# Retiming of the HGRN level schedule that interleaves attention-level matmuls with the input-projection chunks

A Trainium2 kernel in raw Bass, reviewed for correctness before it was run.

## The reference

~~~python
import jax, jax.numpy as jnp
from jax import lax
import numpy as np
D_MODEL = 2048
BATCH = 1
SEQ = 256
DEPTH = 2
N_MIXERS = 2
HGRN_EXPAND = 128
HGRN_HEADS = D_MODEL // HGRN_EXPAND
HGRN_F_DIM = HGRN_HEADS * HGRN_EXPAND
HGRN_I_DIM = D_MODEL
HGRN_HEAD_I = HGRN_I_DIM // HGRN_HEADS
CHUNK = 64
CONV_WIDTH = 3
D_FF = 5632
EPS = 1e-6
N_HGRN = (DEPTH + 1) // 2
N_SC = DEPTH // 2
kernel_name = "hgrn2_shortconv_interleaved_trunk"
def rms_norm(x, w):
    x32 = x.astype(jnp.float32)
    y = x32 * lax.rsqrt(jnp.mean(x32 * x32, axis=-1, keepdims=True) + EPS)
    return (y * w.astype(jnp.float32)).astype(x.dtype)
def causal_dwconv(u, w):
    K = w.shape[0]
    T = u.shape[1]
    up = jnp.pad(u, ((0, 0), (K - 1, 0), (0, 0)))
    return sum(up[:, k:k + T] * w[k] for k in range(K))
def chunked_gated_recurrence(q, k, v, logf):
    B, T, H, dk = q.shape
    dv = v.shape[-1]
    n = T // CHUNK
    def to_chunks(a):
        return a.reshape(B, n, CHUNK, H, a.shape[-1]).transpose(1, 0, 3, 2, 4)
    causal = jnp.tril(jnp.ones((CHUNK, CHUNK), dtype=bool))
    def step(S, inp):
        qc, kc, vc, gc = inp
        b = jnp.cumsum(gc, axis=2)
        rel = b[:, :, :, None, :] - b[:, :, None, :, :]
        rel = jnp.where(causal[:, :, None], rel, -jnp.inf)
        A = jnp.einsum('bhtd,bhsd,bhtsd->bhts', qc, kc, jnp.exp(rel))
        o = jnp.einsum('bhts,bhsv->bhtv', A, vc) + jnp.einsum('bhtd,bhdv->bhtv', qc * jnp.exp(b), S)
        b_last = b[:, :, -1:, :]
        S = jnp.exp(b_last[:, :, 0, :])[..., None] * S + jnp.einsum(
            'bhsd,bhsv->bhdv', kc * jnp.exp(b_last - b), vc)
        return S, o
    S0 = jnp.zeros((B, H, dk, dv), jnp.float32)
    _, o = lax.scan(step, S0, (to_chunks(q), to_chunks(k), to_chunks(v), to_chunks(logf)))
    return o.transpose(1, 0, 3, 2, 4).reshape(B, T, H * dv)
def hgrn2_mixer(xn, w_in, lb, out_gain, w_out):
    B, T, _ = xn.shape
    proj = xn @ w_in
    q, fr, v, g = jnp.split(proj, [HGRN_F_DIM, 2 * HGRN_F_DIM, 2 * HGRN_F_DIM + HGRN_I_DIM], axis=-1)
    q = jax.nn.silu(q.astype(jnp.float32)) * (HGRN_EXPAND ** -0.5)
    f = lb + (1.0 - lb) * jax.nn.sigmoid(fr.astype(jnp.float32))
    k = 1.0 - f
    logf = jnp.log(f)
    def heads(a, d):
        return a.reshape(B, T, HGRN_HEADS, d).astype(jnp.float32)
    o = chunked_gated_recurrence(heads(q, HGRN_EXPAND), heads(k, HGRN_EXPAND),
                                 heads(v, HGRN_HEAD_I), heads(logf, HGRN_EXPAND))
    o = rms_norm(o, out_gain) * jax.nn.silu(g.astype(jnp.float32))
    return (o @ w_out.astype(jnp.float32)).astype(xn.dtype)
def short_conv_mixer(xn, w_in, conv_w, w_out):
    proj = xn @ w_in
    gb, gc, h = jnp.split(proj, 3, axis=-1)
    y = gb * causal_dwconv(gc * h, conv_w)
    return y @ w_out
def conv_glu_ffn(xn, w_up, conv_w, w_down):
    u = causal_dwconv(xn @ w_up, conv_w)
    gate, val = jnp.split(u, 2, axis=-1)
    return (jax.nn.silu(gate) * val) @ w_down
def setup_inputs(seed: int = 0) -> dict:
    key = jax.random.key(seed)
    ks = jax.random.split(key, 16)
    f32 = jnp.float32
    def w(k, shape, fan_in):
        return jax.random.normal(k, shape, f32) * (fan_in ** -0.5)
    def gain(k, shape):
        return 1.0 + 0.02 * jax.random.normal(k, shape, f32)
    return {
        "x": jax.random.normal(ks[0], (BATCH, SEQ, D_MODEL), f32),
        "norm_mix": gain(ks[1], (DEPTH, D_MODEL)),
        "norm_ffn": gain(ks[2], (DEPTH, D_MODEL)),
        "hgrn_w_in": w(ks[3], (N_HGRN, D_MODEL, 2 * HGRN_F_DIM + 2 * HGRN_I_DIM), D_MODEL),
        "hgrn_lb_table": 0.1 * jax.random.normal(ks[4], (DEPTH + 1, HGRN_F_DIM), f32),
        "hgrn_out_norm": gain(ks[5], (N_HGRN, HGRN_I_DIM)),
        "hgrn_w_out": w(ks[6], (N_HGRN, HGRN_I_DIM, D_MODEL), HGRN_I_DIM),
        "sc_w_in": w(ks[7], (N_SC, D_MODEL, 3 * D_MODEL), D_MODEL),
        "sc_conv": w(ks[8], (N_SC, CONV_WIDTH, D_MODEL), CONV_WIDTH),
        "sc_w_out": w(ks[9], (N_SC, D_MODEL, D_MODEL), D_MODEL),
        "ffn_w_up": w(ks[10], (DEPTH, D_MODEL, 2 * D_FF), D_MODEL),
        "ffn_conv": w(ks[11], (DEPTH, CONV_WIDTH, 2 * D_FF), CONV_WIDTH),
        "ffn_w_down": w(ks[12], (DEPTH, D_FF, D_MODEL), D_FF),
        "final_norm": gain(ks[13], (D_MODEL,)),
    }
def reference(x, norm_mix, norm_ffn, hgrn_w_in, hgrn_lb_table, hgrn_out_norm, hgrn_w_out,
              sc_w_in, sc_conv, sc_w_out, ffn_w_up, ffn_conv, ffn_w_down, final_norm):
    lb_all = jnp.cumsum(jax.nn.softmax(hgrn_lb_table.astype(jnp.float32), axis=0), axis=0)
    h = x
    for i in range(DEPTH):
        j = i // N_MIXERS
        xn = rms_norm(h, norm_mix[i])
        if i % N_MIXERS == 0:
            mix = hgrn2_mixer(xn, hgrn_w_in[j], lb_all[i], hgrn_out_norm[j], hgrn_w_out[j])
        else:
            mix = short_conv_mixer(xn, sc_w_in[j], sc_conv[j], sc_w_out[j])
        h = h + mix.astype(h.dtype)
        h = h + conv_glu_ffn(rms_norm(h, norm_ffn[i]), ffn_w_up[i], ffn_conv[i], ffn_w_down[i]).astype(h.dtype)
    return rms_norm(h, final_norm)
_drawn_inputs = setup_inputs
def setup_inputs(seed=0):
    import zlib
    import numpy as np
    out = dict(_drawn_inputs(seed))
    spreads = {}
    factors = {'hgrn_lb_table': 7.612, 'hgrn_out_norm': 3.49, 'final_norm': 7.726, 'norm_ffn': 5.137}
    for name, (base, spread) in spreads.items():
        noise = np.random.default_rng([zlib.crc32(name.encode()), seed]).standard_normal(out[name].shape)
        drawn = base * np.exp(spread * noise) if base else spread * noise
        out[name] = __import__('jax').numpy.asarray(drawn.astype(out[name].dtype))
    for name, factor in factors.items():
        out[name] = (out[name] * factor).astype(out[name].dtype)
    return out
~~~

## The kernel before

This version passed the check below.

Parts that the change does not touch are left out, as marked.

~~~python
from contextlib import ExitStack
import concourse.bass as bass
from concourse import mybir
F32 = mybir.dt.float32
F32R = mybir.dt.float32r
U8 = mybir.dt.uint8
ALU = mybir.AluOpType
ACT = mybir.ActivationFunctionType
P = 128
D = 2048
T = 256
FF = 5632
TAPS = 3
EPS = 1e-6
DT = D // P
FT = FF // P
HEADS = 16
TG = 4
GC = TG * P
KC = 2
KW = 4
TW = 2
GW = TW * P
RING = 4
STAGES = 2
SETS = 2
LEVELS = [1, 2, 4, 8, 16, 32, 64, 128]
HALF = P // 2
MASKS = (2 + len(LEVELS) - 1) * P
NORM_MIX, NORM_FFN, LB, OUT_NORM = 0, 2 * DT, 4 * DT, 7 * DT
SC_CONV = 8 * DT
FFN_CONV = SC_CONV + TAPS * DT
FFN_ROWS = 2 * TAPS * 2 * FT
PARS = FFN_CONV + FFN_ROWS
class Phase:
    def __init__(self, before, n, groups, k_tiles, scales=0, corrects=True, parts=2):
        self.n, self.groups, self.cpg, self.parts = n, groups, k_tiles // KC, parts
        self.cpi, self.api = groups * self.cpg, groups * parts
        self.scales, self.corrections = scales, self.api if corrects else 0
        self.c0 = before.c0 + before.n * before.cpi if before else 0
        self.a0 = before.a0 + before.n * before.api if before else 0
        self.scaled0 = before.scaled0 + before.n * before.scales if before else 0
        self.corr0 = before.corr0 + before.n * before.corrections if before else 0
        assert self.cpi % RING == 0 and self.c0 % RING == 0 and self.api % SETS == 0
    def steps(self, first, g):
        if self.parts == 1:
            order = [(0, k) for k in range(self.cpg)]
        elif first and g == 0 and self.cpg == 8:
            order = [(0, 0), (0, 1), (1, 0), (0, 2), (1, 1), (0, 3), (1, 2), (1, 3)]
        else:
            order = [(part, k) for part in range(2) for k in range(self.cpg // 2)]
        last = self.cpg // self.parts - 1
        return [(part, k, k == 0, k == last) for part, k in order]
HGRN_IN = Phase(None, 4, 4, DT, scales=3)
HGRN_OUT = Phase(HGRN_IN, 2, 2, DT)
UP0 = Phase(HGRN_OUT, 11, 2, DT, scales=2)
DOWN0 = Phase(UP0, 2, 2, FT, corrects=False)
SC_IN = Phase(DOWN0, 2, 6, DT, scales=6)
SC_OUT = Phase(SC_IN, 2, 2, DT, corrects=False)
UP1 = Phase(SC_OUT, 11, 2, DT, scales=2)
DOWN1 = Phase(UP1, 2, 2, FT, corrects=False, parts=1)
CHUNKS = DOWN1.c0 + DOWN1.n * DOWN1.cpi
S_X = [0, 2, 3, 4]
S_PAR, S_CONV_PAR = 1, 5
CONV_PAR_AT = 3
X_EARLY = 2
X_LOADED_BEFORE = {1: 1, 3: 2, 4: 3}
X_LATE = {0: 2, 2: 3}
SQUARES_AT = [1, 3, 4, 5]
SQUARES_BY = [4, 8, 16, 24, 32]
S_RS_HGRN = S_CONV_PAR + 1
S_HGRN = S_RS_HGRN + 1
LEVEL, OUTPUT = range(2)
PLAN = [(2, LEVEL, -1), (3, LEVEL, 0), (5, LEVEL, 1), (6, LEVEL, 2), (8, LEVEL, 3), (10, LEVEL, 4),
        (12, LEVEL, 5), (13, LEVEL, 6), (15, LEVEL, 7), (18, OUTPUT, 0)]
V_GROUP = 2
LEAD = 2
HGRN_STAGES = len(PLAN)
RS_AT = 6
LATE_RS_AT = 8
S_RS_OUT = S_HGRN + HGRN_STAGES * HGRN_IN.n
S_RS_UP0, S_RS_SC, S_RS_UP1, S_H = (S_RS_OUT + n for n in (1, 2, 3, 4))
TURN_H_AT = [6, 9, 12, 15]
def loop(e, phase, body, peel_last=False):
    body(0, True)
    end = phase.n - peel_last
    if end > 2:
        with e.Fori(1, end) as i:
            body(i, False)
    elif end == 2:
        body(1, False)
    if peel_last:
        body(phase.n - 1, False)
def trunk(nc, x, norm_mix, norm_ffn, hgrn_w_in, hgrn_lb_table, hgrn_out_norm, hgrn_w_out, sc_w_in, sc_conv,
          sc_w_out, ffn_w_up, ffn_conv, ffn_w_down, final_norm, identity, level_masks, out):
    with ExitStack() as ctx:
        def sb(name, shape, dt=F32):
            return ctx.enter_context(nc.sbuf_tensor(name, shape, dt))
        def sem(name):
            return ctx.enter_context(nc.semaphore(name))
        with nc.sbuf_tensor("act", [P, FT, 2, T], F32R) as act:
            pass
        act_low = sb("act_low", [P, DT, 2, T], F32R)
        scratch_at = ExitStack()
        def scratch(name, shape, dt=F32):
            return scratch_at.enter_context(nc.sbuf_tensor(name, shape, dt))
        fpre = scratch("fpre", [P, TG, T])
        suf = scratch("suf", [P, TG, T])
        qh = scratch("qh", [P, TG, T])
        kh = scratch("kh", [P, TG, T])
        ql = scratch("ql", [P, 2, TG, P])
        kl = scratch("kl", [P, 2, TG, P])
        vt = scratch("vt", [P, TG, 2, P])
        a_diag = scratch("a_diag", [P, TG, 2, P])
        a_off = scratch("a_off", [P, TG, P])
        o_sb = scratch("o_sb", [P, TG, T])
        x_mirror = scratch("x_mirror", [P, DT, 2, P], F32R)
        sq_mirror = scratch("sq_mirror", [P, 2, P])
        scratch_at.close()
        x_tok = scratch("x_tok", [P, T // P, D])
        rows = scratch("rows", [P, 7, P])
        scratch_at.close()
        act_high = sb("act_high", [P, FT - DT, 2, T], F32R)
        h = sb("h", [P, DT, T])
        h_tok = scratch("h_tok", [P, T // P, D])
        final_w = scratch("final_w", [P, D])
        scratch_at.close()
        xn = sb("xn", [P, DT, 2, T], F32R)
        raw = sb("raw", [P, RING, KW, GW])
        w_parts = sb("w_parts", [P, RING, KW, 2, GW], F32R)
        corr = sb("corr", [P, TW, T])
        pad = sb("pad", [P, TG, T + TAPS - 1])
        ta = sb("ta", [P, TG, T])
        tb = sb("tb", [P, TG, T])
        sq_acc = sb("sq_acc", [P, 2, T])
        std = sb("std", [P, T + 2])
        rs = sb("rs", [P, T + 2])
        sq_tok = sb("sq_tok", [P, DT // TG, T // P])
        sq_part = sb("sq_part", [P, T // P])
        par = sb("par", [P, PARS])
        lb = sb("lb", [P, HEADS])
        one_less_lb = sb("one_less_lb", [P, HEADS])
        lb_max = sb("lb_max", [P, HEADS])
        lb_exp = sb("lb_exp", [P, 3, HEADS])
        ident = sb("ident", [P, P])
        ones = sb("ones", [P, P])
        masks = sb("masks", [P, MASKS], U8)
        acc = ctx.enter_context(nc.psum_tensor("acc", [P, SETS, TW, 2 * T], F32))
        side = ctx.enter_context(nc.psum_tensor("side", [P, STAGES, TG * T], F32))
        w_loaded = [sem(f"w_loaded{n}") for n in range(RING)]
        loads_begun = sem("loads_begun")
        x_loaded = [sem(f"x_loaded{n}") for n in range(DT // TG)]
        rows_loaded, conv_rows_loaded = sem("rows_loaded"), sem("conv_rows_loaded")
        ident_loaded, masks_loaded = sem("ident_loaded"), sem("masks_loaded")
        hi_ready = sem("hi_ready")
        lo_ready = sem("lo_ready")
        chunk_used = sem("chunk_used")
        acc_free = sem("acc_free")
        corr_ready = sem("corr_ready")
        scaled_ready = sem("scaled_ready")
        stage_done = sem("stage_done")
        stage_free = sem("stage_free")
        inits = sem("inits")
        chain = sem("chain")
        late_chain = sem("late_chain")
        once_chain = sem("once_chain")
        par_ready = sem("par_ready")
        lb_max_ready = sem("lb_max_ready")
        lb_exp_ready = sem("lb_exp_ready")
        h_ready = sem("h_ready")
        sq_ready = sem("sq_ready")
        sq_sum = sem("sq_sum")
        xhi_ready = sem("xhi_ready")
        xn_ready = sem("xn_ready")
        mirror_ready = sem("mirror_ready")
        act_ready = sem("act_ready")
        var_ready = sem("var_ready")
        std_ready = sem("std_ready")
        gate_sig = sem("gate_sig")
        conv_ready = sem("conv_ready")
        silu_ready = sem("silu_ready")
        qk_ready = sem("qk_ready")
        final_w_loaded = sem("final_w_loaded")
        h_turned = sem("h_turned")
        sum_ready = sem("sum_ready")
        sq_tok_ready = sem("sq_tok_ready")
        y_ready = sem("y_ready")
        y_scale = sem("y_scale")
        y_tok_ready = sem("y_tok_ready")
        y_scaled = sem("y_scaled")
        y_stored = sem("y_stored")
        y_tok = h[:].rearrange("p j t -> p (j t)").rearrange("p (b n) -> p b n", b=T // P)
        block = ctx.enter_context(nc.Block())
        def mirrored(tokens):
            return tokens[..., ::-1]
        def at(i, per, first):
            return i * per + first
        def rows_of(phase, w, k, part, col):
            if phase.parts == 1:
                return w[k * KC * P:(k + 1) * KC * P, bass.ds(col, GC)].rearrange("(k p) n -> p k n", p=P)
            return w[k * KW * P:(k + 1) * KW * P, bass.ds(col + part * GW, GW)].rearrange("(k p) n -> p k n", p=P)
        def raw_slot(phase, c):
            if phase.parts == 1:
                return raw[:, c % RING].rearrange("p a n -> p (a n)").rearrange("p (k n) -> p k n", k=KC)
            return raw[:, c % RING]
        @block.sync
        def _(sp):
            def stream(phase, w, column):
                def body(i, first):
                    for g in range(phase.groups):
                        for kk, (part, k, _, _) in enumerate(phase.steps(first, g)):
                            c = phase.c0 + g * phase.cpg + kk
                            if first and phase is HGRN_IN and g == 0 and kk in X_LOADED_BEFORE:
                                load_x(X_LOADED_BEFORE[kk])
                                if X_LOADED_BEFORE[kk] == DT // TG - 1:
                                    load_late_parameters()
                            sp.wait_ge(lo_ready, at(i, phase.cpi, c + 1))
                            sp.sem_inc(loads_begun, 1)
                            sp.dma_start(raw_slot(phase, c), rows_of(phase, w, k, part, column(i, g))) \
                                .then_inc(w_loaded[c % RING], 16)
                loop(sp, phase, body)
            def load_x(g):
                sp.dma_start(x_tok[:, :, g * GC:(g + 1) * GC],
                             x[0, :, g * GC:(g + 1) * GC].rearrange("(b p) n -> p b n", p=P)).then_inc(x_loaded[g], 16)
            def load_late_parameters():
                sp.dma_start(rows[0:TAPS * DT, 1, :], sc_conv.rearrange("l a (t p) -> (l a t) p", p=P)) \
                    .then_inc(conv_rows_loaded, 16)
                fc = ffn_conv.rearrange("l a (t p) -> (l a t) p", p=P)
                sp.dma_start(rows[:, 2:6, :], fc[0:4 * P, :].rearrange("(t p) n -> p t n", p=P)) \
                    .then_inc(conv_rows_loaded, 16)
                sp.dma_start(rows[0:FFN_ROWS - 4 * P, 6, :], fc[4 * P:FFN_ROWS, :]).then_inc(conv_rows_loaded, 16)
                sp.dma_start(masks[:], level_masks).then_inc(masks_loaded, 16)
            load_x(0)
            sp.wait_ge(rows_loaded, 16 * 4)
            stream(HGRN_IN, hgrn_w_in[0], lambda i, g: i * GC + [D, 0, 2 * D, 3 * D][g])
            stream(HGRN_OUT, hgrn_w_out[0], lambda i, g: i * (2 * GC) + g * GC)
            stream(UP0, ffn_w_up[0], lambda i, g: i * GC + g * FF)
            stream(DOWN0, ffn_w_down[0], lambda i, g: i * (2 * GC) + g * GC)
            stream(SC_IN, sc_w_in[0], lambda i, g: i * (2 * GC) + (g // 3) * GC + [D, 2 * D, 0][g % 3])
            stream(SC_OUT, sc_w_out[0], lambda i, g: i * (2 * GC) + g * GC)
            stream(UP1, ffn_w_up[1], lambda i, g: i * GC + g * FF)
            stream(DOWN1, ffn_w_down[1], lambda i, g: i * (2 * GC) + g * GC)
            y = out[0].rearrange("(b p) n -> p b n", p=P)
            for n in (2, 0, 3, 1):
                sp.wait_ge(*((y_scaled, n + 1) if n < 2 else (y_tok_ready, n - 1)))
                sp.dma_start(y[:, :, n * GC:(n + 1) * GC], y_tok[:, :, n * GC:(n + 1) * GC]).then_inc(y_stored, 16)
            sp.wait_ge(y_stored, 16 * (DT // TG))
        @block.gpsimd
        def _(pool):
            for t in (ones, sq_acc, pad):
                nc.gpsimd.memset(t[:], 1.0 if t is ones else 0.0).then_inc(inits, 1)
            nc.gpsimd.memset(a_diag[:], 0.0).then_inc(inits, 1)
        @block.scalar
        def _(act_e):
            act_e.dma_start(ident[:], identity).then_inc(ident_loaded, 16)
            n = 0
            for w in (norm_mix, norm_ffn, hgrn_lb_table, hgrn_out_norm):
                a = w.rearrange("a (t p) -> (a t) p", p=P)
                act_e.dma_start(rows[n:n + a.shape[0], 0, :], a).then_inc(rows_loaded, 16)
                n += a.shape[0]
            def split(i, phase, c):
                act_e.wait_ge(w_loaded[c % RING], at(i, 4 * phase.cpi, 16 * (c // RING + 1)))
                act_e.wait_ge(chunk_used, at(i, phase.cpi, c + 1))
                nc.scalar.activation(w_parts[:, c % RING, :, 0, :], raw[:, c % RING], ACT.Copy).then_inc(hi_ready, 1)
            def correction(i, phase, g, part, c):
                act_e.wait_ge(chunk_used, at(i, phase.cpi, c + 1 + RING))
                a = g * phase.parts + part
                act_e.wait_ge(acc_free, at(i, phase.api, phase.a0 + a + SETS))
                if phase is HGRN_IN and g == V_GROUP:
                    for b in range(T // P):
                        o = nc.scalar.activation(corr[:, b, :], acc[:, a % SETS, b, T:], ACT.Copy,
                                                 scale=rs[:, T + b:T + b + 1])
                else:
                    o = nc.scalar.activation(corr[:], acc[:, a % SETS, :, T:], ACT.Copy)
# ... lines 275 to 402 left out
        def _(dve):
# ... lines 404 to 650 left out
            def take_stage(i, stage):
                s = S_HGRN + stage
                _, what, m = PLAN[stage]
                src = side[:, s % STAGES]
                if what == OUTPUT:
# ... lines 656 to 704 left out
            def last_take(i, g, kk):
                for stage, (after, what, _) in enumerate(PLAN):
                    if what == LEVEL and g * HGRN_IN.cpg + kk - 2 * HGRN_IN.cpg == after + 2:
                        dve.wait_ge(stage_free, at(i, HGRN_STAGES, S_HGRN + stage + 1 + STAGES))
            def hgrn(i, first, g, kk):
# ... lines 710 to 729 left out
                if first and (g, kk) == (0, last):
                    rms(0, S_RS_HGRN, T + 2)
                for stage, (after, _, _) in enumerate(PLAN):
                    if n == after + 1:
                        take_stage(i, stage)
# ... lines 735 to 739 left out
                if (g, kk) == (1, 0):
# ... lines 741 to 746 left out
                    v.tensor_scalar(kl[:, 1], mirrored(fpre[:, :, P:]), -1.0, 1.0, ALU.mult, ALU.add)
                for after, what, m in PLAN:
                    if what == LEVEL and 0 <= m < len(LEVELS) - 1 and n == after - LEAD + 1:
                        prefixes(i, m)
                if not first:
                    output_steps(i - 1, g, kk)
                if n == 0:
# ... lines 754 to 756 left out
                    dve.wait_ge(qk_ready, at(i, 1 + len(LEVELS), 1))
                for after, what, m in PLAN:
                    if what == LEVEL and m >= 0 and n == after - LEAD:
                        level_operands(i, m)
            phase_of(HGRN_IN, hgrn, ahead=last_take, into=lambda g: ta)
# ... lines 762 to 840 left out
        def _(pe):
# ... lines 842 to 952 left out
            def hgrn(i, first, g, kk):
# ... lines 954 to 962 left out
                n = g * HGRN_IN.cpg + kk - 2 * HGRN_IN.cpg
                for s, (after, what, m) in enumerate(PLAN):
                    if n != after or what == OUTPUT:
                        continue
                    if what == LEVEL:
                        pe.wait_ge(qk_ready, at(i, 1 + len(LEVELS), m + 2))
                        if m < 0:
# ... lines 970 to 977 left out
            G = DT // TG
# ... lines 979 to 992 left out
_INS = ["x", "norm_mix", "norm_ffn", "hgrn_w_in", "hgrn_lb_table", "hgrn_out_norm", "hgrn_w_out", "sc_w_in",
        "sc_conv", "sc_w_out", "ffn_w_up", "ffn_conv", "ffn_w_down", "final_norm"]
def kernel(**inputs):
# ... lines 996 to 1005 left out
    args = [nc.dram_tensor(k, a.shape, mybir.dt.from_np(a.dtype), kind="ExternalInput").ap() for k, a in arrays.items()]
    args.append(nc.dram_tensor("out", (1, T, D), F32, kind="ExternalOutput").ap())
# ... lines 1008 to 1010 left out
~~~

## The change

The HGRN mixer builds its gated attention matrix level by level, and `PLAN` states after which weight chunk the TensorEngine runs each level. The operand preparation, the prefix updates and the PSUM takes on the VectorEngine all derive their slots from the same table. The edit runs level 0 one chunk later, after chunk 4 instead of chunk 3, so that the diagonal stage and level 0 no longer sit in adjacent chunks and the VectorEngine has more time before the first level.

~~~diff
--- before.py
+++ after.py
@@ -70,9 +70,9 @@
 SQUARES_BY = [4, 8, 16, 24, 32]
 S_RS_HGRN = S_CONV_PAR + 1
 S_HGRN = S_RS_HGRN + 1
 LEVEL, OUTPUT = range(2)
-PLAN = [(2, LEVEL, -1), (3, LEVEL, 0), (5, LEVEL, 1), (6, LEVEL, 2), (8, LEVEL, 3), (10, LEVEL, 4),
+PLAN = [(2, LEVEL, -1), (4, LEVEL, 0), (5, LEVEL, 1), (6, LEVEL, 2), (8, LEVEL, 3), (10, LEVEL, 4),
         (12, LEVEL, 5), (13, LEVEL, 6), (15, LEVEL, 7), (18, OUTPUT, 0)]
 V_GROUP = 2
 LEAD = 2
 HGRN_STAGES = len(PLAN)
~~~

## The check

The check is the build for the chip, then a run in the instruction-level simulator with its race detector on. The run must end, and the outputs must be finite and agree with the reference within bounds. The ways it can end:

A. it passes
B. a data race: two accesses to the same memory (SBUF, PSUM or DRAM) that nothing orders, a PSUM bank conflict among them
C. a semaphore race: a wait that different increments can meet, or an increment or clear that is not ordered with a wait and can change what the wait sees
D. deadlock or hang: instructions wait on each other for ever, whether the build finds the cycle, the simulator stops, or the run times out
E. NaN or inf turns up in an output or on the way
F. wrong values: finite, but they differ from the reference by more than the check allows
G. a read of memory that was never written or still holds another tile's data, or an access out of bounds
H. the build refuses the kernel: no space, an operand or instruction that the hardware rules do not allow, or a check of the builder such as low-precision accumulation
I. the chip stops the program with an error

## The review, before the run

Every use of `PLAN` that places an event in a chunk is relative to `after`, so the edit moves five events of level 0. With n the chunk index counted from the V group:
- operands (`n == after - LEAD`): 1 → 2
- prefixes (`n == after - LEAD + 1`): 2 → 3
- matmuls on PE: 3 → 4
- take (`n == after + 1`): 4 → 5
- `last_take` (`after + 2`): 5 → 6

**Level operands `ql`, `kl` (highest risk).** Both are `[P, 2, TG, P]`. A level pairs 128 query tokens with 128 key tokens out of T = 256, so one level fills `[TG, P]` and the leading 2 is most plausibly a slot chosen by `m % 2`. The visible write of `kl[:, 1]` at `(1, 0)` fits level -1, since -1 % 2 = 1.

DVE writes a slot in `level_operands(i, m)`, PE reads it at `after[m]`, and DVE writes it again for level m+2. The forward direction is `pe.wait_ge(qk_ready, at(i, 1 + len(LEVELS), m + 2))`. The only reverse order the shown code suggests is at `take_stage`, which must be ordered after PE's stage to read `side`. It sits earlier in the DVE body than `level_operands`.

The slot is therefore safe when `after[m] + 1 <= after[m+2] - 2`, a gap of at least 3. Old gaps, m = -1 to 5: 5-2=3, 6-3=3, 8-5=3, 10-6=4, 12-8=4, 13-10=3, 15-12=3. All hold, several exactly.

The new gap for m = 0 is 6-4 = 2. At n = 4 DVE runs `level_operands(i, 2)` into slot 0, while PE reads slot 0 for level 0 at its own n = 4. The take of level 0 is now at n = 5.

Other waits do not close this. The chunk ring (`RING = 4`) holds DVE's chunk n only behind PE's weight matmuls of chunk n, not behind the level matmuls that PE issues after them. `last_take` at n = 4 covers stage 0 only, and it is DVE waiting on its own take. PE's wait for `qk_ready` of 2 is still met once level 2 has raised it to 4. By the Trainium skill's architecture page, engines run in parallel and only semaphores order them. With DVE ahead, level 0 could also multiply level 2's operands. A separate `stage_done` wait inside the hidden `level_operands` would save it; the exact old gaps suggest there is none.

**`side` PSUM.** Two stages of 4 KiB, two banks each. Stage 3 (n = 6) reuses stage 1's slot, taken at n = 5; stage 2 (n = 5) reuses stage 0's, taken at n = 3. Safe.

**`a_diag` takes.** The first takes are now at n = 3, 5, 6, 7, and each stage's `last_take` falls at 4, 6, 7, 8. Each self-wait comes no later than the chunk of the next take, and the `ahead` hook should run first. Safe.

**`fpre`, `suf`.** Order stays operands 0 (n=2), prefixes 0 (3), operands 1 (3), prefixes 1 (4), operands 2 (4). Prefixes followed by operands in one chunk already occurred at n = 4. Safe.

**Counts.** `qk_ready` still rises 9 per trip and stages are still 10 per trip; `S_RS_OUT` and later numbers do not move. No wait gains or loses an increment.

**Deadlock.** Level 0 needs chunk 4 and operands from n = 2; its take at n = 5 needs PE at n = 4; level 2 at n = 6 needs that take. There is no cycle.

**Loop edges.** Level 7 and the output stage keep their places, so the carry into the next trip is unchanged.

**Shapes, dtypes, initialisation, numerics.** No instruction or operand changes; only issue order does.

Least trusted: the reuse of `ql[:, 0]` and `kl[:, 0]` by level 2 at n = 4 while level 0 is still unread. Wrong values would follow as well, but the race detector should report the unordered accesses first.

A 0.12, B 0.76, C 0.02, D 0.04, E 0.01, F 0.03, G 0.01, H 0.005, I 0.005

Forecast: B.

## The result

The version failed with a data race.

~~~text
RaceCondition: Single-core race (core 0)
WRITE(ql) without proper synchronization with prior op READ(ql) which is PE instruction #390, but this WRITE is only synchronized with PE instructions through #389.
Prior Instruction I-7190 :  PE Matmult wait:S[stage_free]>=9 out=[dt.float32@side_set:[[2048, 128], [1, 128]]] in=[dt.float32@ql_set:[[1024, 128], [1, 128]], dt.float32@kl_set:[[1024, 128], [1, 128]]] start_tensor_calc=True stop_tensor_calc=True tile_size=(128, 128) tile_position=(0, 0) 
Current Instruction I-4121 : DVE TensorTensor wait:S[chain]>=5 out=[dt.float32@ql_set:[[1024, 128], [1, 512]]] in=[dt.float32@qh_set+4:[[1024, 128], [8, 128], [1, 4]], dt.float32@fpre_set+4:[[1024, 128], [8, 128], [1, 4]]] op=AluOpType.mult 
~~~

## The repair

A later version passed the same check. Against the failing version:

~~~diff
--- before.py
+++ after.py
@@ -65,19 +65,19 @@
 CONV_PAR_AT = 3
 X_EARLY = 2
 X_LOADED_BEFORE = {1: 1, 3: 2, 4: 3}
 X_LATE = {0: 2, 2: 3}
 SQUARES_AT = [1, 3, 4, 5]
 SQUARES_BY = [4, 8, 16, 24, 32]
 S_RS_HGRN = S_CONV_PAR + 1
 S_HGRN = S_RS_HGRN + 1
 LEVEL, OUTPUT = range(2)
-PLAN = [(2, LEVEL, -1), (4, LEVEL, 0), (5, LEVEL, 1), (6, LEVEL, 2), (8, LEVEL, 3), (10, LEVEL, 4),
+PLAN = [(2, LEVEL, -1), (4, LEVEL, 0), (5, LEVEL, 1), (7, LEVEL, 2), (8, LEVEL, 3), (10, LEVEL, 4),
         (12, LEVEL, 5), (13, LEVEL, 6), (15, LEVEL, 7), (18, OUTPUT, 0)]
 V_GROUP = 2
 LEAD = 2
 HGRN_STAGES = len(PLAN)
 RS_AT = 6
 LATE_RS_AT = 8
 S_RS_OUT = S_HGRN + HGRN_STAGES * HGRN_IN.n
 S_RS_UP0, S_RS_SC, S_RS_UP1, S_H = (S_RS_OUT + n for n in (1, 2, 3, 4))
 TURN_H_AT = [6, 9, 12, 15]
~~~

## Why

**The fault.** The line is `PLAN = [(2, LEVEL, -1), (4, LEVEL, 0), (5, LEVEL, 1), (6, LEVEL, 2), ...`. Level 0 moved to chunk 4, while level 2, which shares its operand slot, stayed at chunk 6.

**Reading the message.** `ql` is `[P, 2, TG, P]`, so a partition row is 2·4·128 = 1024 elements and each slot is 512.

- The write goes to `ql_set:[[1024, 128], [1, 512]]`: offset 0, the whole of slot 0. Its source `qh_set+4:[[1024, 128], [8, 128], [1, 4]]` takes four elements out of every eight, starting at 4. That is half-block size 4, or `LEVELS[2]`, so the write prepares level 2.
- The read is a Matmult on slot 0 of `ql` and `kl`, into `side` at offset 0. `S_HGRN` is 7, since `S_CONV_PAR` is 5. Level 0 is entry 1 of `PLAN`, so its stage number is 8, and 8 % `STAGES` = 0 matches the output.
- `last_take` expects the take of stage s to leave `stage_free` at s + 1 + `STAGES`. A slot's first user would then wait for s + 1, which is 9 for stage 8 with i = 0. So the read is level 0 in the peeled first trip, on the first of `TG` heads. The PE wait line itself is not printed, so this step is inferred.

**Order of events.** DVE runs `level_operands(i, m)` at `n == after - LEAD`, which for level 2 is n = 4. The take of level 0 comes at `n == after + 1`, now n = 5. Chunk n = 5 is where DVE would learn that PE had finished level 0.

In the old plan both events fell at n = 4. `take_stage` stands above `level_operands` in the `hgrn` body, so the take came first. After the edit the overwrite comes one chunk before the take.

The message agrees. The write waits only on `chain`, and what DVE knows of PE ends at #389, one instruction before the read at #390. No other wait orders the two.

**The rule.** With slots alternating by level, `after[m] + 1 <= after[m+2] - LEAD` is needed, so levels m and m+2 must be at least 3 chunks apart. The passing plan had 6 − 3 = 3; the failing one has 6 − 4 = 2.

**The repair.** The single changed entry `(7, LEVEL, 2)` removes the fault.

- Level 2's operands move to n = 5, the chunk in which level 0 is taken, and the take comes first within that chunk.
- The gap from level 0 to level 2 is 3 again, and from level 2 to level 4 it is 10 − 7 = 3. The other pairs are unchanged and were already at least 3.
- The level 0 entry stays at 4.

This is a cure: the overwrite now follows a point at which DVE has waited for the reading matmuls. The other lines in the repair's diff are context. Putting level 0 back at 3 in the failing version, with level 2 left at 6, gives the version that passed before.

**Not settled.** The bodies of `level_operands` and `take_stage` are mostly left out. That an ordering wait comes by the chunk of the take is therefore inferred from the three outcomes. The tool names only `ql`; by the same arithmetic `kl` slot 0 is exposed, but no message shows it. The message does not say what #389 is. It names the read as the prior op, so it reports a missing order and does not show that the write overtook the read.

## On a chip

It could do harm: if VectorE reached level 2's operand write before TensorE had read slot 0, level 0 would multiply level 2's operands and give wrong attention terms, and nothing shown names an error that would report it. This rests on the code and on the Trainium skill's architecture overview, by which engines run in parallel and only semaphores order their accesses. Nothing shown says whether the real timing would bring the two together.

## The review in hindsight

The review was right in letter and in place. The deciding step turned the reuse of a two-slot operand buffer into a minimum distance: "`after[m] + 1 <= after[m+2] - 2`, a gap of at least 3". It then evaluated every pair and found "The new gap for m = 0 is 6-4 = 2".

It also placed the overwrite correctly at n = 4, in slot 0, by `level_operands(i, 2)` against level 0's read, one chunk before the take at n = 5. The tool's message names exactly this pair.

Among the links inferred, because the bodies are left out, were slot choice by `m % 2` and the absence of a separate `stage_done` wait in `level_operands`. The review said so for both. The message bears them out: the write goes to slot 0 and waits only on `chain`.

## What to carry to other kernels

When an entry of a schedule table moves, list every event derived from it (prepare, use, release), and for each double-buffered operand compare the release of one user with the prepare of the next user of the same slot, two entries later. Where the passing table meets that distance with no slack, treat the distance as a rule and recompute it against the users of the same slot before and after the moved entry. A semaphore that orders producer before consumer says nothing about the consumer's read against the next overwrite; find the wait that carries that direction, and check that it still comes first in the writer's code order.
